# A change to a kernel

A Trainium2 kernel in Tile for eight cores. Each change is traced through the code before it is run; then its result is given, and at the end why.

## The inputs

From the reference program:

~~~python
D_MODEL = 1024
BATCH = 1
SEQ = 512
DEPTH = 2
GRID_W = 64
CTX_LEN = 256
N_MIXERS = 3
FFN_HIDDEN = -(-8 * D_MODEL // (3 * 256)) * 256
CONV_WIDTH = 3
MLA_HEADS = D_MODEL // 64
MLA_Q_LORA = 3 * D_MODEL // 4
MLA_KV_LORA = D_MODEL // 4
MLA_NOPE = 64
MLA_ROPE = 32
MLA_V = 64
DIFF_HEADS = 8
DIFF_HEAD_DIM = D_MODEL // (2 * DIFF_HEADS)
ROPE_THETA = 10000.0
NORM_EPS = 1e-6
Q_BLOCK = 128
kernel_name = 'hybrid_conv_mla_diffattn_dit_trunk'
~~~

The reference program's inputs, by name, type and shape, before any split over the cores:

~~~text
x: bfloat16 [1, 512, 1024]
c: bfloat16 [1, 1024]
ctx: bfloat16 [1, 256, 1024]
c_ctx: bfloat16 [1024]
norm_mix_g: bfloat16 [2, 1024]
norm_ffn_g: bfloat16 [2, 1024]
mod_w: bfloat16 [2, 1024, 6144]
mod_b: bfloat16 [2, 6144]
ffn_w_gate: bfloat16 [2, 1024, 2816]
ffn_w_up: bfloat16 [2, 1024, 2816]
ffn_w_down: bfloat16 [2, 2816, 1024]
conv_w_in: bfloat16 [1, 1024, 3072]
conv_k: bfloat16 [1, 3, 1024]
conv_b: bfloat16 [1, 1024]
conv_w_out: bfloat16 [1, 1024, 1024]
mla_w_in: bfloat16 [1, 1024, 1056]
mla_q_norm_g: bfloat16 [1, 768]
mla_w_q_up: bfloat16 [1, 768, 1536]
mla_kv_norm_g: bfloat16 [1, 256]
mla_w_kv_up: bfloat16 [1, 256, 2048]
mla_qn_nope_g: bfloat16 [1, 64]
mla_qn_rope_g: bfloat16 [1, 32]
mla_kn_nope_g: bfloat16 [1, 64]
mla_kn_rope_g: bfloat16 [1, 32]
mla_w_out: bfloat16 [1, 1024, 1024]
diff_w_in: bfloat16 [0, 1024, 3072]
diff_qn_g: bfloat16 [0, 64]
diff_kn_g: bfloat16 [0, 64]
diff_lq1: bfloat16 [0, 64]
diff_lk1: bfloat16 [0, 64]
diff_lq2: bfloat16 [0, 64]
diff_lk2: bfloat16 [0, 64]
diff_sub_g: bfloat16 [0, 128]
diff_w_out: bfloat16 [0, 1024, 1024]
~~~

## The kernel

This version passes the check below. Parts that the changes do not touch are left out, as marked.

~~~python
import ml_dtypes
import numpy as np
from concourse import bass, mybir
import concourse.tile as tile
BF = mybir.dt.bfloat16
F16 = mybir.dt.float16
F32 = mybir.dt.float32
I32 = mybir.dt.int32
ALU = mybir.AluOpType
ACT = mybir.ActivationFunctionType
AX = mybir.AxisListType
G = [list(range(8))]
N_CORES = 8
D = 1024
FS = 352
EPS = 1e-6
SC = 2.0 ** -6
MS = 64.0
MT = [(0, 128), (128, 128), (256, 96)]
def input_shard_spec():
    eight = ("core_a", "core_b", "hbm")
    return {
# ... lines 23 to 28 left out
def _rope_np():
    inv = 10000.0 ** (-np.arange(0, 16, 2, dtype=np.float32) / 16)
    row = np.repeat(np.arange(8, dtype=np.float32), 64)
    col = np.tile(np.arange(64, dtype=np.float32), 8)
# ... lines 33 to 42 left out
def kernel(tc, ins, outs):
    nc = tc.nc
    out = outs[0]
    V, S, P, PE = nc.vector, nc.scalar, nc.gpsimd, nc.tensor
# ... lines 47 to 67 left out
    ET = mybir.EngineType
    with ExitStack() as es:
# ... lines 70 to 72 left out
        psB = es.enter_context(tc.psum_pool(name="psB", bufs=2))
        es.enter_context(tc.manual_schedule(engines={ET.PE, ET.Activation, ET.DVE, ET.SP}))
        _n = [0]
        def T(shape, dt, name, tag=None, pool=sb):
            _n[0] += 1
            return pool.tile(list(shape), dt, name="%s_%d" % (name, _n[0]), tag=tag or "%s_%d" % (name, _n[0]))
        def W(shape, dt, name):
            return T(shape, dt, name, name, wk)
        def PA(shape, dt=F32):
            return T(shape, dt, "pa", "pa", psA)
        def PB(shape, dt=F32):
            return T(shape, dt, "pb", "pb", psB)
        def load(dst, src, eng=None):
            return (eng or nc.sync).dma_start(out=dst, in_=src)
        def after(load_inst, inst):
            tc.add_manual_dep(load_inst.ins, inst.ins.name, mybir.DependencyInfo(mybir.DependencyClass.Sync, mybir.DependencyReason.DATA), reason="order of loads")
        def exchange(dst, src, repeat=None, rearrange=None, stream=None):
            with tc.collective(replica_groups=G, shared_outs=[dst], sems=1, stream=stream) as cc:
                (rs,) = cc.sems
                inc = cc.remote_dma_broadcast_einops(dst, src, remote_sem=rs, repeat=repeat, rearrange=rearrange)
                cc.wait_inc(rs, inc, acquire=[dst])
        kp_ = lambda ap: ap.rearrange("(k p) n -> p k n", p=128)
        col = lambda ap: ap.rearrange("(a b) -> a b", b=1)
        rows = lambda ap: ap.rearrange("(a b) -> a b", b=128)
        xall = T([128, 6, 1024], BF, "xall", "mod1")
        crow = T([16, 128], BF, "crow")
        cstb = T([128, 576], BF, "cstb")
# ... lines 100 to 104 left out
        load(cstb[:], cst_d[:, :], nc.scalar)
        pid = nc.sync.partition_id()
        modA = T([128, 8, 256], BF, "modA", "modA")
        load(modA[:], kp_(ins["mod_w"][0, :, bass.ds(pid * 256, 256)]))
        win = T([128, 8, 3, 128], BF, "win", "win")
        def load_x(p):
            s_ = ins["x"][0, 256 * p:256 * p + 256, :] if p < 2 else ins["ctx"][0, :, :]
            for h in range(2):
                load(xall[:, 2 * p + h, :], s_[128 * h:128 * h + 128, :])
        def load_win(j):
            load(win[:, :, j, :], kp_(ins["conv_w_in"][0, :, bass.ds(pid * 128 + 1024 * j, 128)]))
        load_x(0)
        load(vrow[0:48, :], rows(ins["mod_b"][0, :]))
        load(vrow[48:64, :], ins["norm_mix_g"][:, :].rearrange("l (a b) -> (l a) b", b=128))
        load_win(1)
        load_x(1)
        load_win(2)
        load_win(0)
        load_x(2)
        load(vrow[64:80, :], ins["norm_ffn_g"][:, :].rearrange("l (a b) -> (l a) b", b=128))
        load(vrow[80:86, :], rows(ins["mla_q_norm_g"][0, :]))
        load(vrow[86:88, :], rows(ins["mla_kv_norm_g"][0, :]))
        load(vrow[88:91, :], ins["conv_k"][0, :, bass.ds(pid * 128, 128)])
        load(vrow[91:92, :], ins["conv_b"][0:1, bass.ds(pid * 128, 128)])
        modB = T([128, 8, 512], BF, "modB", "modB")
        for h in range(2):
            load(modB[:, 4 * h:4 * h + 4, :], kp_(ins["mod_w"][0, 512 * h:512 * h + 512, bass.ds(pid * 512 + 2048, 512)]))
        xl = T([96, 1024], BF, "xl", "xl")
        for p in range(2):
            load(xl[32 * p:32 * p + 32, :], ins["x"][0, bass.ds(pid * 32 + 256 * p, 32), :])
        load(xl[64:96, :], ins["ctx"][0, bass.ds(pid * 32, 32), :])
        cwo = T([128, 8, 1024], BF, "cwo", "wout")
        for h in range(8):
            load(cwo[:, h, :], ins["conv_w_out"][0, 128 * h:128 * h + 128, :])
        def load_ffn(l):
            wg = T([128, 8, FS], BF, "wg", "wg")
            wu = T([128, 8, FS], BF, "wu", "wu")
            wd = T([128, 3, 1024], BF, "wd", "wd")
            for w_, n_ in ((wg, "ffn_w_gate"), (wu, "ffn_w_up")):
                for h in range(2):
                    load(w_[:, 4 * h:4 * h + 4, :], kp_(ins[n_][l, 512 * h:512 * h + 512, :]))
            load(wd[:, 0, :], ins["ffn_w_down"][l, 0:128, :])
            load(wd[:, 1, :], ins["ffn_w_down"][l, 128:256, :])
            load(wd[0:96, 2, :], ins["ffn_w_down"][l, 256:352, :])
            return wg, wu, wd
        ffnw = {0: load_ffn(0)}
        vrow1 = T([48, 128], BF, "vrow1")
        load(vrow1[:], rows(ins["mod_b"][1, :]))
        gq = T([96, 1], BF, "gq")
        gk = T([128, 1], BF, "gk")
# ... lines 155 to 162 left out
        wq = T([128, 6, 192], BF, "wq")
        wkn = T([128, 2, 128], BF, "wkn")
        wv = T([128, 2, 128], BF, "wv")
        def late_loads(first):
            mod1 = T([128, 8, 768], BF, "mod1", "mod1")
            for h in range(8):
                l = load(mod1[:, h, :], ins["mod_w"][1, 128 * h:128 * h + 128, bass.ds(pid * 768, 768)])
                after(l, first)
            mwi = T([128, 8, 1056], BF, "mwi", "mwi")
            for h in range(8):
                load(mwi[:, h, :], ins["mla_w_in"][0, 128 * h:128 * h + 128, :])
            load(wq[:], kp_(ins["mla_w_q_up"][0, :, :]))
            for h in range(2):
                for w_, o in ((wkn, 0), (wv, 64)):
                    load(w_[:, :, 64 * h:64 * h + 64], kp_(ins["mla_w_kv_up"][0, :, 128 * h + o:128 * h + o + 64]))
            load(qcs[64:96, :, :], qcs_d[:, :].rearrange("p (a b) -> p a b", a=2))
            load(kct[64:96, :, :], kcs_d[bass.ds(pid, 1), :, :, :].rearrange("o a p n -> p (o a) n"))
            mwo = T([128, 8, 1024], BF, "mwo", "wout")
            for h in range(8):
                load(mwo[:, h, :], ins["mla_w_out"][0, 128 * h:128 * h + 128, :])
            return mod1, mwi, mwo
        idb = cstb[:, 0:128]
        bdq = cstb[0:96, 128:224]
        bdk = cstb[:, 224:352]
        idh = cstb[:, 352:480].bitcast(F16)
        rotm = cstb[0:96, 480:576].bitcast(F16)
        def const(shape, val, name, dt=BF):
            t = T(shape, dt, name)
            P.memset(t[:], val)
            return t
        epst = const([128, 1], EPS, "epst", F32)
        on1024 = const([128, 128], 1.0 / 1024, "on1024")
        zb = [const([128, 258], 0.0, "zb", F32) for _ in range(3)]
        on256 = const([128, 128], 1.0 / 256, "on256")
        on32 = const([96, 128], 1.0 / 32, "on32")
        epsQ = const([128, 32], EPS * 0.75 * 1024 / 128, "epsQ")
        epsKV = const([128, 32], EPS * 256 / 128, "epsKV")
        eps32 = const([96, 32], EPS, "eps32")
        qT = [T([97, 512], F16, "qT") for _ in range(2)]
        kT = [T([97, 768], F16, "kT") for _ in range(2)]
        Va = T([128, 6, 2, 128], F16, "Va")
        P.memset(Va[:, :, 0, 64:128], 1.0)
        P.memset(Va[:, :, 1, 0:64], 1.0)
# ... lines 206 to 209 left out
        def newton(x, shape, tag):
# ... lines 211 to 224 left out
            return r[:]
        def lnexp_rsqrt(x, shape, tag, scale=1.0, bias=True):
            l = W(shape, F32, tag)
            S.activation(l[:], x, ACT.Ln, bias=epst[0:shape[0], 0:1] if bias else 0.0, scale=scale)
            S.activation(l[:], l[:], ACT.Exp, scale=-0.5)
            return l
        def table(silu):
            S.preload_act_table_set("silu_and_others" if silu else "natural_log_exp_and_others")
        def mm(out, lhsT, rhs, k, n):
            return PE.matmul(out, lhsT=lhsT, rhs=rhs, start=(k == 0), stop=(k == n - 1))
        table(True)
# ... lines 236 to 239 left out
        table(False)
        def modvec(w, nch, name):
            loc = T([128, nch * 2], F32, name + "l")
            full = T([128, 8, nch * 2], F32, name + "f")
            ps = PB([128, nch * 2])
            for j in range(nch):
                for k in range(8):
                    mm(ps[:, 2 * j:2 * j + 2], w[:, k, 128 * j:128 * j + 128], scT[:, k, :], k, 8)
            S.copy(loc[:], ps[:])
            exchange(full[:], loc[:], repeat="R p f -> S p R f")
            return full
# ... lines 251 to 256 left out
        def gain(vec, gcol, name):
            o = T([128, 8, 2], F32, name)
            for s_ in range(2):
                V.scalar_tensor_tensor(o[:, :, s_], vec[:, :, s_], 1.0, gcol, ALU.add, ALU.mult)
            return o
        def bc(vec, p, n=32):
            return vec[:, :, p // 2:p // 2 + 1].to_broadcast([128, 8, n])
        fA = modvec(modA, 2, "mA")
        ss = T([128, 6], F32, "ss")
        diag = T([128, 6, 128], F16, "diag")
        def stats(p):
            i = 2 * p
            j1 = W([128, 1024], BF, "junkA")
            S.activation(j1[:], xall[:, i, :], ACT.Square, accum_out=ss[:, i:i + 1])
            j2 = W([128, 1024], BF, "junkV")
            V.tensor_tensor_reduce(j2[:], xall[:, i + 1, :], xall[:, i + 1, :], 1.0, 0.0, ALU.mult, ALU.add, ss[:, i + 1:i + 2])
            r = lnexp_rsqrt(ss[:, i:i + 2], [128, 2], "rxw%d" % p, scale=1.0 / 1024)
            for q in range(2):
                V.tensor_scalar(diag[:, i + q, :], idh, r[:, q:q + 1], None, ALU.mult)
        aT = [T([128, 8, 256], F16, "aT", "af%d" % p) for p in range(3)]
        ptx = {}
        def trans(p, b):
            pt = PA([128, 2, 256])
            for k2 in range(2):
                for q in range(2):
                    k = 2 * b + k2
                    PE.matmul(pt[:, k2, 128 * q:128 * q + 128], lhsT=xall[:, 2 * p + q, 128 * k:128 * k + 128], rhs=diag[:, 2 * p + q, :], start=True, stop=True)
            ptx[p, b] = pt
        def evac(p, b):
            s_ = p // 2
            for k2 in range(2):
                k = 2 * b + k2
                if b % 2 == 0:
                    S.activation(aT[p][:, k, :], ptx[p, b][:, k2, :], ACT.Identity, bias=sh0[:, k, s_:s_ + 1], scale=G0[:, k, s_:s_ + 1])
                else:
                    V.tensor_scalar(aT[p][:, k, :], ptx[p, b][:, k2, :], G0[:, k, s_:s_ + 1], sh0[:, k, s_:s_ + 1], ALU.mult, ALU.add)
        vT = T([128, 128], F32, "vT")
        pcon, rby = {}, []
        def w_in(p):
            pcon[p] = (PA([128, 2, 256]), PA([128, 256]))
            for j, o in ((1, pcon[p][0][:, 0, :]), (2, pcon[p][0][:, 1, :]), (0, pcon[p][1][:])):
                for k in range(8):
                    mm(o, win[:, k, j, :], aT[p][:, k, :], k, 8)
        def conv(p):
            pcu, pb_ = pcon[p]
            csb = W([128, 256], F32, "csb")
            S.copy(csb[:], pcu[:, 0, :])
            z = zb[p]
            V.tensor_tensor(z[:, 1:257], csb[:], pcu[:, 1, :], ALU.mult)
            if p == 0:
                hs = T([128, 1], F32, "hs")
                V.tensor_copy(hs[:], ph[:, 0:1])
                V.tensor_tensor(z[:, 257:258], hs[:], ph[:, 1:2], ALU.mult)
            elif p == 1:
                V.tensor_copy(z[:, 0:1], zb[0][:, 256:257])
            y = W([128, 256], F32, "y")
            S.activation(y[:], z[:, 0:256], ACT.Identity, bias=cb, scale=ck[0])
            V.scalar_tensor_tensor(y[:], z[:, 1:257], ck[1], y[:], ALU.mult, ALU.add)
            V.scalar_tensor_tensor(y[:], z[:, 2:258], ck[2], y[:], ALU.mult, ALU.add)
            by = T([128, 8, 32], F16, "by")
            V.scalar_tensor_tensor(by[:].rearrange("p s i -> p (s i)"), y[:], SC, pb_[:], ALU.mult, ALU.mult)
            rb = T([128, 8, 32], F16, "rb")
            exchange(rb[:], by[:], rearrange="R p S f -> S p R f", stream="p%d" % p)
            rby.append(rb)
        stats(0)
        pv = PB([128, 128], BF)
        PE.transpose(pv[0:128, 0:64], vrow[0:64, :], idb[0:64, 0:64])
        V.tensor_copy(vT[:, 0:64], pv[:, 0:64])
        mA = addbias(fA, 2, vT[:, 0:16], "mA")
        sh0 = mA[:, 0:8, :]
        G0 = gain(mA[:, 8:16, :], vT[:, V_MIX:V_MIX + 8], "G0")
        for b in range(4):
            trans(0, b)
        for b in range(4):
            evac(0, b)
        stats(1)
        for b in range(4):
            trans(1, b)
        w_in(0)
        for b in range(4):
            evac(1, b)
        stats(2)
        ph = PB([128, 2])
        for jj in (1, 2):
            for k in range(8):
                mm(ph[:, jj - 1:jj], win[:, k, jj, :], aT[1][:, k, 0:1], k, 8)
        pv2 = PB([128, 128], BF)
        PE.transpose(pv2[:], vrow[:], idb)
        V.tensor_copy(vT[:, 64:128], pv2[:, 64:128])
        ck = [vT[:, V_CK + j:V_CK + j + 1] for j in range(3)]
        cb = vT[:, V_CB:V_CB + 1]
        conv(0)
        for b in range(4):
            trans(2, b)
        w_in(1)
        for b in range(4):
            evac(2, b)
        conv(1)
        fB = modvec(modB, 4, "mB")
        w_in(2)
        px = PA([128, 8, 96], BF)
        for k in range(8):
            PE.transpose(px[:, k, :], xl[:, 128 * k:128 * k + 128], idb[0:96, 0:96])
        h0 = [T([128, 8, 32], F32, "h0", "h0%d" % i) for i in range(3)]
        for p in range(3):
            S.copy(h0[p][:], px[:, :, 32 * p:32 * p + 32])
        mB = addbias(fB, 4, vT[:, 16:48], "mB")
        g1 = T([128, 8, 2], F32, "g1")
        V.tensor_scalar(g1[:], mB[:, 0:8, :], 1.0 / SC, None, ALU.mult)
        S0 = mB[:, 8:16, :]
        G0f = gain(mB[:, 16:24, :], vT[:, V_FFN:V_FFN + 8], "G0f")
        g2 = T([128, 8, 2], F32, "g2")
        n = 32
        def resid(h, ps, gate, name, tag=None):
            t = W([128, 8, n], F32, "rs")
            V.tensor_tensor(t[:], ps[:], gate, ALU.mult)
            o = T([128, 8, n], F32, name, tag)
            V.tensor_tensor(o[:], t[:], h[:], ALU.add)
            return o
        class NormMod:
            def __init__(self, h, gE, p):
                self.p = p
                self.sq = W([128, 8, n], BF, "sq%d" % p)
# ... lines 380 to 382 left out
            def mms(self):
                self.pm = PB([128, n])
                for k in range(8):
                    mm(self.pm[:], on1024[:], self.sq[:, k, :], k, 8)
            def out(self, sE, name, newt=False):
                if newt:
                    x = W([128, n], F32, "nnx")
                    V.tensor_scalar(x[:], self.pm[:], EPS, None, ALU.add)
                    r = newton(x[:], [128, n], "nn")
                else:
                    r = lnexp_rsqrt(self.pm[:], [128, n], "nnl")[:]
                V.tensor_tensor(self.hg[:], self.hg[:], r.unsqueeze(1).to_broadcast([128, 8, n]), ALU.mult)
                a = T([128, 8, n], F16, name, "%s_%d" % (name, self.p))
                V.tensor_tensor(a[:], self.hg[:], sE, ALU.add)
                return a
        def proj_local(w, rhs_k):
            ps = PA([128, 8, n])
            for m in range(8):
                for k in range(8):
                    mm(ps[:, m, :], w[:, k, 128 * m:128 * m + 128], rhs_k(k), k, 8)
            return ps
        class FFN:
            def __init__(self, l, p, a):
                self.l, self.p = l, p
                self.af = T([128, 8, 8 * n], F16, "af", "af%d" % p)
                exchange(self.af[:], a[:].rearrange("p k n -> p (k n)"), repeat="R p f -> S p R f", stream="p%d" % p)
                self.afv = self.af[:].rearrange("p r (k n) -> p r k n", k=8)
                self.act = T([128, 3, 8 * n], F16, "act", "act%d" % p)
                self.part = T([128, 8, 8, n], F16, "part", "part%d" % p)
                self.ps = {}
                self.first = None
            def proj(self, m, which):
                w = ffnw[self.l][which]
                m0, mw = MT[m]
                ps = PA([128, 8, n])
                for k in range(8):
                    i = mm(ps[0:mw], w[:, k, m0:m0 + mw], self.afv[:, :, k, :], k, 8)
                    self.first = self.first or i
                self.ps[which] = ps
            def gu(self, m):
                mw = MT[m][1]
                sg = W([128, 8, n], F32, "sg%d" % (m % 2))
                S.activation(sg[0:mw], self.ps[0][0:mw], ACT.Silu)
                f = lambda t: t[0:mw].rearrange("p r n -> p (r n)")
                V.scalar_tensor_tensor(self.act[0:mw, m, :], f(self.ps[1]), SC, f(sg), ALU.mult, ALU.mult)
            def gateup(self, m):
                self.proj(m, 0)
                self.proj(m, 1)
                self.gu(m)
            def down(self, b, eng):
                wd = ffnw[self.l][2]
                pd = PA([128, 2, 8 * n])
                for m2 in range(2):
                    m = 2 * b + m2
                    for k, (k0, kw) in enumerate(MT):
                        mm(pd[:, m2, :], wd[0:kw, k, 128 * m:128 * m + 128], self.act[0:kw, k, :], k, 3)
                o = self.part[:, :, 2 * b:2 * b + 2, :]
                i = pd[:].rearrange("p m (s n) -> p s m n", s=8)
                if eng is S:
                    S.copy(o, i)
                else:
                    V.tensor_copy(o, i)
            def send(self):
                self.rp = T([128, 8, 8 * n], F16, "rp", "rp%d" % self.p)
                exchange(self.rp[:], self.part[:].rearrange("p s m n -> p s (m n)"), rearrange="R p S f -> S p R f", stream="p%d" % self.p)
            def reduce(self):
                pr = PA([128, 8, n])
                for r in range(8):
                    mm(pr[:].rearrange("p k n -> p (k n)"), idh, self.rp[:, r, :], r, 8)
                return pr
        h1, f = [None] * 3, [None] * 3
        ps0 = proj_local(cwo, lambda k: rby[0][:, k, :])
        h1[0] = resid(h0[0], ps0, bc(g1, 0), "h1", "h10")
        nr0 = NormMod(h1[0], bc(G0f, 0), 0)
        ps1 = proj_local(cwo, lambda k: rby[1][:, k, :])
        nr0.mms()
        a = nr0.out(bc(S0, 0), "a0")
        f[0] = FFN(0, 0, a)
        conv(2)
        h1[1] = resid(h0[1], ps1, bc(g1, 1), "h1", "h11")
        nr1 = NormMod(h1[1], bc(G0f, 1), 1)
        nr1.mms()
        a = nr1.out(bc(S0, 1), "a0")
        f[1] = FFN(0, 1, a)
        ps2 = proj_local(cwo, lambda k: rby[2][:, k, :])
        h1[2] = resid(h0[2], ps2, bc(g1, 2), "h1", "h12")
        nr2 = NormMod(h1[2], bc(G0f, 2), 2)
        f[0].proj(0, 0)
        nr2.mms()
        a = nr2.out(bc(S0, 2), "a0")
        f[2] = FFN(0, 2, a)
        table(True)
        f[0].proj(0, 1)
        f[0].gu(0)
        f[0].gateup(1)
        f[0].gateup(2)
        mod1, mwi, mwo = late_loads(f[0].first)
        for b in range(4):
            f[0].down(b, (S, V)[b % 2])
        f[0].send()
        V.tensor_scalar(g2[:], mB[:, 24:32, :], 1.0 / SC, None, ALU.mult)
        v1 = PB([128, 48], BF)
        PE.transpose(v1[:], vrow1[:], idb[0:48, 0:48])
        vT1 = T([128, 48], F32, "vT1")
        S.copy(vT1[:], v1[:])
        gq32 = T([96, 1], F32, "gq32")
        gk32 = T([128, 1], F32, "gk32")
        gkr32 = T([96, 1], F32, "gkr32")
        S.copy(gq32[:], gq[:])
        S.copy(gk32[:], gk[:])
        S.copy(gkr32[64:96], gkr[64:96])
# ... lines 494 to 497 left out
        class Latents:
            def __init__(self, p, a1):
                self.p = p
                self.q = 192 if p < 2 else 0
# ... lines 502 to 512 left out
            def post(self):
                q = self.q
                self.sk = W([96, 32], BF, "sqK")
                S.activation(self.sk[64:96], self.pk[64:96], ACT.Square)
                self.sq = W([128, 256], BF, "sqL")
                S.activation(self.sq[:, 0:q + 64], self.pl[:], ACT.Square)
                self.lg = W([128, 256], F32, "lg")
                V.tensor_tensor(self.lg[:, 0:q + 64], self.pl[:], gL[:, 192 - q:256], ALU.mult)
            def norms(self, newt=False):
                q, sq, sk = self.q, self.sq, self.sk
                pm = PA([128, 96])
                PE.matmul(pm[:, 0:32], lhsT=on32[64:96, :], rhs=sk[64:96, :], start=True, stop=False)
                PE.matmul(pm[:, 0:32], lhsT=on32[64:96, :], rhs=eps32[64:96, :], start=False, stop=True)
                for m in range(2):
                    PE.matmul(pm[:, 32:64], lhsT=on256[:], rhs=sq[:, q + 32 * m:q + 32 * m + 32], start=(m == 0), stop=False)
                PE.matmul(pm[:, 32:64], lhsT=on256[:], rhs=epsKV[:], start=False, stop=True)
                w_ = 64
                if q:
                    w_ = 96
                    for m in range(6):
                        PE.matmul(pm[:, 64:96], lhsT=on1024[:], rhs=sq[:, 32 * m:32 * m + 32], start=(m == 0), stop=False)
                    PE.matmul(pm[:, 64:96], lhsT=on1024[:], rhs=epsQ[:], start=False, stop=True)
                if newt:
                    r = newton(pm[:, 0:w_], [128, w_], "nw%d" % w_)
                else:
                    r = lnexp_rsqrt(pm[:, 0:w_], [128, w_], "nl%d" % w_, bias=False)[:]
                lg, lt = self.lg, lts[self.p]
                self.kn = W([96, 32], F16, "kn")
                dst = self.kn[64:96] if q else lt[64:96, 64:96]
                V.scalar_tensor_tensor(dst, self.pk[64:96], gkr32[64:96, 0:1], r[64:96, 0:32], ALU.mult, ALU.mult)
                c3 = lambda ap, m: ap.rearrange("p (m n) -> p m n", m=m)
                V.tensor_tensor(c3(lt[:, q:q + 64], 2), c3(lg[:, q:q + 64], 2), r[:, 32:64].unsqueeze(1).to_broadcast([128, 2, 32]), ALU.mult)
                if q:
                    V.tensor_tensor(c3(lt[:, 0:192], 6), c3(lg[:, 0:192], 6), r[:, 64:96].unsqueeze(1).to_broadcast([128, 6, 32]), ALU.mult)
            def send(self):
                p, q, lt = self.p, self.q, lts[self.p]
                if q:
                    kn = self.kn
                    prk = PB([96, 32])
                    PE.matmul(prk[64:96, :], lhsT=rotm[64:96, 64:96], rhs=kn[64:96, :], start=True, stop=True)
                    k1 = W([96, 32], F32, "k1")
                    V.tensor_tensor(k1[64:96], kn[64:96], kct[64:96, p, 0:32], ALU.mult)
                    k2 = W([96, 32], F32, "k2")
                    V.tensor_tensor(k2[64:96], prk[64:96], kct[64:96, p, 32:64], ALU.mult)
                    V.tensor_tensor(lt[64:96, 256:288], k1[64:96], k2[64:96], ALU.add)
                rl = T([128, 8, q + 96], F16, "rl", ("modB", "win", "rlc")[p])
                exchange(rl[:], lt[:], repeat="R p f -> S p R f", stream="p%d" % p)
                rL.append(rl)
        class QK:
            def __init__(self, p):
                self.p = p
                self.q = 192 if p < 2 else 0
                self.qs = slice(256 * p, 256 * p + 256)
            def k_mm(self):
                p, q, rl = self.p, self.q, rL[self.p]
                self.pkn = PA([128, 8, 32])
                for k in range(2):
                    mm(self.pkn[:], wkn[:, k, :], rl[:, :, q + 32 * k:q + 32 * k + 32], k, 2)
                self.sqk = W([128, 256], BF, "sqk")
                S.activation(self.sqk[:], self.pkn[:].rearrange("p r n -> p (r n)"), ACT.Square)
                self.kvc = W([128, 2, 256], F16, "kvc%d" % p)
                for k in range(2):
                    V.tensor_copy(self.kvc[:, k, :].rearrange("p (r n) -> p r n", r=8), rl[:, :, q + 32 * k:q + 32 * k + 32])
            def k_norm(self):
                pm = PA([128, 256])
                PE.matmul(pm[:], lhsT=bdk, rhs=self.sqk[:], start=True, stop=True)
                self.rk = lnexp_rsqrt(pm[:], [128, 256], "junkV")
            def k_out(self):
                p, q, qs = self.p, self.q, self.qs
                for h in range(2):
                    hs_ = slice(64 * h, 64 * h + 64)
                    V.scalar_tensor_tensor(kT[h][0:64, qs], self.pkn[hs_].rearrange("p r n -> p (r n)"), gk32[hs_, 0:1], self.rk[hs_, :], ALU.mult, ALU.mult)
                    V.tensor_copy(kT[h][64:96, qs].rearrange("p (r n) -> p r n", r=8), rL[p][64:96, :, q + 64:q + 96])
            def v(self):
                p = self.p
                pvv = PA([128, 2, 128])
                for t in range(2):
                    for k in range(2):
                        mm(pvv[:, t, :], self.kvc[:, k, 128 * t:128 * t + 128], wv[:, k, :], k, 2)
                S.copy(Va[:, 2 * p:2 * p + 2, 0, 0:64], pvv[:, :, 0:64])
                S.copy(Va[:, 2 * p:2 * p + 2, 1, 64:128], pvv[:, :, 64:128])
            def q_mm(self):
                rl = rL[self.p]
                self.pq = PA([96, 2, 256])
                for h in range(2):
                    for k in range(6):
                        mm(self.pq[:, h, :].rearrange("p (r n) -> p r n", r=8), wq[:, k, 96 * h:96 * h + 96], rl[:, :, 32 * k:32 * k + 32], k, 6)
                self.sqq = W([96, 512], BF, "sqq")
                S.activation(self.sqq[:], self.pq[:].rearrange("p h n -> p (h n)"), ACT.Square)
            def q_norm(self):
                pm = PA([96, 512])
                PE.matmul(pm[:], lhsT=bdq, rhs=self.sqq[:], start=True, stop=True)
                self.rq = lnexp_rsqrt(pm[:], [96, 512], "junkA")
            def q_out(self):
                for h in range(2):
                    V.scalar_tensor_tensor(qT[h][0:96, self.qs], self.pq[:, h, :], gq32[:, 0:1], self.rq[:, 256 * h:256 * h + 256], ALU.mult, ALU.mult)
            def q_rope(self):
                qs = self.qs
                prq = PA([96, 2, 256])
                for h in range(2):
                    PE.matmul(prq[:, h, :], lhsT=rotm, rhs=qT[h][0:96, qs], start=True, stop=True)
                for h in range(2):
                    t1 = W([96, 256], F32, "csb")
                    V.tensor_tensor(t1[64:96], prq[64:96, h, :], qcs[64:96, 1, qs], ALU.mult)
                    t2 = W([96, 256], F32, "y")
                    V.tensor_tensor(t2[64:96], qT[h][64:96, qs], qcs[64:96, 0, qs], ALU.mult)
                    V.tensor_tensor(qT[h][64:96, qs], t1[64:96], t2[64:96], ALU.add)
        h2 = [None] * 3
        def chain_a(p):
            pr = f[p].reduce()
            h2[p] = resid(h1[p], pr, bc(g2, p), "h2", "h0%d" % p)
            return NormMod(h2[p], bc(G1f, p), p)
        f[1].gateup(0)
        fM = modvec(mod1, 6, "m1")
        f[1].proj(1, 0)
        m1 = addbias(fM, 6, vT1[:], "m1")
        S1 = m1[:, 0:8, :]
        G1f = gain(m1[:, 8:16, :], vT[:, V_MIX + 8:V_MIX + 16], "G1f")
        nr = chain_a(0)
        f[1].proj(1, 1)
        f[1].gu(1)
        nr.mms()
        f[1].gateup(2)
        a = nr.out(bc(S1, 0), "a1", newt=True)
        for b in range(2):
            f[1].down(b, S)
        la = Latents(0, a)
        la.post()
        for b in range(2, 4):
            f[1].down(b, S)
        f[1].send()
        la.norms(newt=True)
        f[2].gateup(0)
        la.send()
        f[2].proj(1, 0)
        nr = chain_a(1)
        f[2].proj(1, 1)
        f[2].gu(1)
        nr.mms()
        f[2].gateup(2)
        table(False)
        a = nr.out(bc(S1, 1), "a1")
        qk = [QK(p) for p in range(3)]
        f[2].down(0, S)
        qk[0].k_mm()
        f[2].down(1, S)
        la = Latents(1, a)
        la.post()
        f[2].down(2, S)
        la.norms()
        f[2].down(3, V)
        f[2].send()
        la.send()
        ffnw[1] = load_ffn(1)
        qk[0].q_mm()
        qk[0].k_norm()
        qk[0].q_norm()
        qk[0].k_out()
        qk[0].q_out()
        qk[0].v()
        qk[0].q_rope()
        nr = chain_a(2)
        qk[1].k_mm()
        qk[1].q_mm()
        nr.mms()
        a = nr.out(bc(S1, 2), "a1")
        qk[1].k_norm()
        la = Latents(2, a)
        qk[1].k_out()
        la.post()
        qk[1].q_norm()
        la.norms()
        la.send()
        qk[1].q_out()
        qk[1].v()
        qk[1].q_rope()
        SCALE = 96.0 ** -0.5
        nm = T([128, 2, 2, 4], F32, "nm")
        def smax_lat(p, h):
            for t in (2 * p, 2 * p + 1):
                ps = PA([128, 512])
                PE.matmul(ps[:], lhsT=qT[h][0:96, 128 * t:128 * t + 128], rhs=kT[h][0:96, 0:512], start=True, stop=True)
                V.tensor_reduce(nm[:, 0, h, t:t + 1], ps[:], AX.X, ALU.max, negate=True)
        def smax_ctx(p, h):
            ps = PA([128, 2, 256])
            for t2 in range(2):
                t = 2 * p + t2
                PE.matmul(ps[:, t2, :], lhsT=qT[h][0:96, 128 * t:128 * t + 128], rhs=kT[h][0:96, 512:768], start=True, stop=True)
            V.tensor_reduce(nm[:, 1, h, 2 * p:2 * p + 2], ps[:], AX.X, ALU.max, negate=True)
        def rowmax(p, h):
            pmr = PB([97, 256])
            for t2 in range(2):
                t = 2 * p + t2
                V.tensor_scalar(nmz[h][t][:, 96:97], nm[:, 0, h, t:t + 1], nm[:, 1, h, t:t + 1], 1.0 / MS, ALU.min, ALU.mult)
                PE.matmul(pmr[:, 128 * t2:128 * t2 + 128], lhsT=nmz[h][t][:], rhs=idh, start=True, stop=True)
            V.tensor_copy(qT[h][96:97, 256 * p:256 * p + 256], pmr[96:97, :])
        oTs = [T([128, 8, 32], F16, "oT") for _ in range(2)]
        class Attend:
            def __init__(self, p, h):
                self.p, self.h = p, h
                qs = slice(256 * p, 256 * p + 256)
                self.pes = []
                for g in range(3):
# ... lines 716 to 721 left out
                    self.pes.append(pe)
            def pv(self):
                p, h = self.p, self.h
                po = PB([128, 256])
                for kt in range(6):
                    mm(po[:], Va[:, kt, h, :], self.pes[kt // 2][:, kt % 2, :], kt, 6)
                osl = slice(64 * h, 64 * h + 64)
                ssl = slice(64 - 64 * h, 128 - 64 * h)
                ri = W([128, 256], F32, "ri")
                S.activation(ri[osl, :], po[ssl, :], ACT.Ln)
                S.activation(ri[osl, :], ri[osl, :], ACT.Exp, scale=-1.0)
                V.tensor_tensor(oTs[p][osl].rearrange("p r n -> p (r n)"), po[osl, :], ri[osl, :], ALU.mult)
        def exch_o(p):
            ro = T([128, 8, 32], F16, "ro")
            exchange(ro[:], oTs[p][:], rearrange="R p S f -> S p R f", stream="p%d" % p)
            return ro
        h3, fL, ros = [None] * 2, [None] * 2, [None] * 2
        def mid_a(p):
            ps = proj_local(mwo, lambda k: ros[p][:, k, :])
            h3[p] = resid(h2[p], ps, bc(m1[:, 16:24, :], 0), "h3", "h1%d" % p)
            return NormMod(h3[p], bc(G1ff, 0), p)
        def tail(p, f_):
            pr = f_.reduce()
            t = W([128, 8, 32], F32, "rs")
            V.tensor_tensor(t[:], pr[:], bc(g2s, 0), ALU.mult)
            hb = T([128, 8, 32], BF, "hb", "hb")
            V.tensor_tensor(hb[:], t[:], h3[p][:], ALU.add)
            pt = PA([32, 1024], BF)
            for k in range(8):
                PE.transpose(pt[:, 128 * k:128 * k + 128], hb[:, k, :], idb)
            fo = T([32, 1024], BF, "fo", "xl")
            S.copy(fo[:, 0:512], pt[:, 0:512])
            V.tensor_copy(fo[:, 512:1024], pt[:, 512:1024])
            rf = T([32, 8, 1024], BF, "rf", ("mwi", "mod1")[p])
            exchange(rf[:], fo[:], repeat="R p f -> S p R f", stream="p%d" % p)
            nc.sync.dma_start(out=out[0, 256 * p:256 * p + 256, :].rearrange("(r i) d -> i r d", r=8), in_=rf[:])
        for h in range(2):
            smax_lat(0, h)
        qk[2].k_mm()
        qk[2].k_norm()
        qk[2].k_out()
        qk[2].v()
        for h in range(2):
            smax_ctx(0, h)
        for h in range(2):
            rowmax(0, h)
        at0 = Attend(0, 0)
        smax_lat(1, 0)
        smax_ctx(1, 0)
        at1 = Attend(0, 1)
        at0.pv()
        smax_lat(1, 1)
        smax_ctx(1, 1)
        at1.pv()
        ros[0] = exch_o(0)
        for h in range(2):
            rowmax(1, h)
        G1ff = gain(m1[:, 32:40, :], vT[:, V_FFN + 8:V_FFN + 16], "G1ff")
        g2s = T([128, 8, 2], F32, "g2s")
        V.tensor_scalar(g2s[:], m1[:, 40:48, :], 1.0 / SC, None, ALU.mult)
        at0 = Attend(1, 0)
        at1 = Attend(1, 1)
        at0.pv()
        nr = mid_a(0)
        at1.pv()
        ros[1] = exch_o(1)
        nr.mms()
        fL[0] = FFN(1, 0, nr.out(bc(m1[:, 24:32, :], 0), "a1f"))
        nr = mid_a(1)
        nr.mms()
        fL[1] = FFN(1, 1, nr.out(bc(m1[:, 24:32, :], 0), "a1f"))
        table(True)
        f0, f1 = fL
        for m in range(3):
            f0.gateup(m)
        for b in range(4):
            f0.down(b, (S, V)[b % 2])
        f0.send()
        f1.gateup(0)
        f1.gateup(1)
        tail(0, f0)
        f1.gateup(2)
        for b in range(4):
            f1.down(b, (S, V)[b % 2])
        f1.send()
        tail(1, f1)
~~~

## The check

Each version is built for the chip and then run in the instruction-level simulator with its race detector on. The run must end, and the outputs must be finite and agree with the reference within bounds. A version can fail by a data race, a semaphore race, a deadlock, NaN or inf, wrong values, a read of memory that it has not written, or a refusal by the build. The simulator fills memory that was never written with NaN and refuses most reads of bytes that still belong to an earlier tile. Tile gives a tile its slot at its first write; tiles of one tag take their slots in the order in which the code first writes them, while other ready work may be reordered; a deadlock over slots is found when the kernel is built.

## Change 1, to the kernel above

~~~diff
--- before.py
+++ after.py
@@ -82,8 +82,14 @@
             return T(shape, dt, "pa", "pa", psA)
         def PB(shape, dt=F32):
             return T(shape, dt, "pb", "pb", psB)
-        def load(dst, src, eng=None):
-            return (eng or nc.sync).dma_start(out=dst, in_=src)
+        big = []
+        def load(dst, src, eng=None, deep=0):
+            l = (eng or nc.sync).dma_start(out=dst, in_=src)
+            if deep:
+                if len(big) >= deep:
+                    after(l, big[-deep])
+                big.append(l)
+            return l
         def after(load_inst, inst):
             tc.add_manual_dep(load_inst.ins, inst.ins.name, mybir.DependencyInfo(mybir.DependencyClass.Sync, mybir.DependencyReason.DATA), reason="order of loads")
         def exchange(dst, src, repeat=None, rearrange=None, stream=None):
@@ -116,8 +122,8 @@
         load_x(0)
         load(vrow[0:48, :], rows(ins["mod_b"][0, :]))
         load(vrow[48:64, :], ins["norm_mix_g"][:, :].rearrange("l (a b) -> (l a) b", b=128))
+        load_x(1)
         load_win(1)
-        load_x(1)
         load_win(2)
         load_win(0)
         load_x(2)
@@ -127,25 +133,25 @@
         load(vrow[88:91, :], ins["conv_k"][0, :, bass.ds(pid * 128, 128)])
         load(vrow[91:92, :], ins["conv_b"][0:1, bass.ds(pid * 128, 128)])
         modB = T([128, 8, 512], BF, "modB", "modB")
-        for h in range(2):
-            load(modB[:, 4 * h:4 * h + 4, :], kp_(ins["mod_w"][0, 512 * h:512 * h + 512, bass.ds(pid * 512 + 2048, 512)]))
+        for h in range(4):
+            load(modB[:, 2 * h:2 * h + 2, :], kp_(ins["mod_w"][0, 256 * h:256 * h + 256, bass.ds(pid * 512 + 2048, 512)]), deep=3)
         xl = T([96, 1024], BF, "xl", "xl")
         for p in range(2):
             load(xl[32 * p:32 * p + 32, :], ins["x"][0, bass.ds(pid * 32 + 256 * p, 32), :])
         load(xl[64:96, :], ins["ctx"][0, bass.ds(pid * 32, 32), :])
         cwo = T([128, 8, 1024], BF, "cwo", "wout")
         for h in range(8):
-            load(cwo[:, h, :], ins["conv_w_out"][0, 128 * h:128 * h + 128, :])
+            load(cwo[:, h, :], ins["conv_w_out"][0, 128 * h:128 * h + 128, :], deep=4)
         def load_ffn(l):
             wg = T([128, 8, FS], BF, "wg", "wg")
             wu = T([128, 8, FS], BF, "wu", "wu")
             wd = T([128, 3, 1024], BF, "wd", "wd")
             for w_, n_ in ((wg, "ffn_w_gate"), (wu, "ffn_w_up")):
                 for h in range(2):
-                    load(w_[:, 4 * h:4 * h + 4, :], kp_(ins[n_][l, 512 * h:512 * h + 512, :]))
-            load(wd[:, 0, :], ins["ffn_w_down"][l, 0:128, :])
-            load(wd[:, 1, :], ins["ffn_w_down"][l, 128:256, :])
-            load(wd[0:96, 2, :], ins["ffn_w_down"][l, 256:352, :])
+                    load(w_[:, 4 * h:4 * h + 4, :], kp_(ins[n_][l, 512 * h:512 * h + 512, :]), deep=3)
+            load(wd[:, 0, :], ins["ffn_w_down"][l, 0:128, :], deep=3)
+            load(wd[:, 1, :], ins["ffn_w_down"][l, 128:256, :], deep=3)
+            load(wd[0:96, 2, :], ins["ffn_w_down"][l, 256:352, :], deep=3)
             return wg, wu, wd
         ffnw = {0: load_ffn(0)}
         vrow1 = T([48, 128], BF, "vrow1")
@@ -166,11 +172,12 @@
         def late_loads(first):
             mod1 = T([128, 8, 768], BF, "mod1", "mod1")
             for h in range(8):
-                l = load(mod1[:, h, :], ins["mod_w"][1, 128 * h:128 * h + 128, bass.ds(pid * 768, 768)])
-                after(l, first)
+                l = load(mod1[:, h, :], ins["mod_w"][1, 128 * h:128 * h + 128, bass.ds(pid * 768, 768)], deep=3)
+                if h < 3:
+                    after(l, first)
             mwi = T([128, 8, 1056], BF, "mwi", "mwi")
             for h in range(8):
-                load(mwi[:, h, :], ins["mla_w_in"][0, 128 * h:128 * h + 128, :])
+                load(mwi[:, h, :], ins["mla_w_in"][0, 128 * h:128 * h + 128, :], deep=3)
             load(wq[:], kp_(ins["mla_w_q_up"][0, :, :]))
             for h in range(2):
                 for w_, o in ((wkn, 0), (wv, 64)):
@@ -179,7 +186,7 @@
             load(kct[64:96, :, :], kcs_d[bass.ds(pid, 1), :, :, :].rearrange("o a p n -> p (o a) n"))
             mwo = T([128, 8, 1024], BF, "mwo", "wout")
             for h in range(8):
-                load(mwo[:, h, :], ins["mla_w_out"][0, 128 * h:128 * h + 128, :])
+                load(mwo[:, h, :], ins["mla_w_out"][0, 128 * h:128 * h + 128, :], deep=3)
             return mod1, mwi, mwo
         idb = cstb[:, 0:128]
         bdq = cstb[0:96, 128:224]
@@ -191,6 +198,7 @@
             P.memset(t[:], val)
             return t
         epst = const([128, 1], EPS, "epst", F32)
+        c40 = const([128, 1], 40.0, "c40", F32)
         on1024 = const([128, 128], 1.0 / 1024, "on1024")
         zb = [const([128, 258], 0.0, "zb", F32) for _ in range(3)]
         on256 = const([128, 128], 1.0 / 256, "on256")
@@ -327,13 +335,16 @@
         G0 = gain(mA[:, 8:16, :], vT[:, V_MIX:V_MIX + 8], "G0")
         for b in range(4):
             trans(0, b)
+        stats(1)
         for b in range(4):
             evac(0, b)
-        stats(1)
-        for b in range(4):
+        for b in range(2):
             trans(1, b)
         w_in(0)
-        for b in range(4):
+        for b in range(2):
+            evac(1, b)
+        for b in range(2, 4):
+            trans(1, b)
             evac(1, b)
         stats(2)
         ph = PB([128, 2])
@@ -346,9 +357,9 @@
         ck = [vT[:, V_CK + j:V_CK + j + 1] for j in range(3)]
         cb = vT[:, V_CB:V_CB + 1]
         conv(0)
+        w_in(1)
         for b in range(4):
             trans(2, b)
-        w_in(1)
         for b in range(4):
             evac(2, b)
         conv(1)
@@ -408,7 +419,8 @@
                 exchange(self.af[:], a[:].rearrange("p k n -> p (k n)"), repeat="R p f -> S p R f", stream="p%d" % p)
                 self.afv = self.af[:].rearrange("p r (k n) -> p r k n", k=8)
                 self.act = T([128, 3, 8 * n], F16, "act", "act%d" % p)
-                self.part = T([128, 8, 8, n], F16, "part", "part%d" % p)
+                if l == 0:
+                    self.part = T([128, 8, 8, n], F16, "part", "part%d" % p)
                 self.ps = {}
                 self.first = None
             def proj(self, m, which):
@@ -419,16 +431,38 @@
                     i = mm(ps[0:mw], w[:, k, m0:m0 + mw], self.afv[:, :, k, :], k, 8)
                     self.first = self.first or i
                 self.ps[which] = ps
+            def gu_exp(self, m):
+                mw = MT[m][1]
+                e = W([128, 8, n], F32, "sg%d" % (m % 2))
+                S.activation(e[0:mw], self.ps[0][0:mw], ACT.Relu, bias=c40[0:mw, 0:1])
+                S.activation(e[0:mw], e[0:mw], ACT.Exp, bias=c40[0:mw, 0:1], scale=-1.0)
+                S.activation(e[0:mw], e[0:mw], ACT.Ln, bias=1.0)
+                S.activation(e[0:mw], e[0:mw], ACT.Exp, scale=-1.0)
+                f = lambda t: t[0:mw].rearrange("p r n -> p (r n)")
+                V.scalar_tensor_tensor(f(e), f(self.ps[0]), -40.0, f(e), ALU.max, ALU.mult)
+                V.scalar_tensor_tensor(self.act[0:mw, m, :], f(self.ps[1]), SC, f(e), ALU.mult, ALU.mult)
             def gu(self, m):
                 mw = MT[m][1]
                 sg = W([128, 8, n], F32, "sg%d" % (m % 2))
                 S.activation(sg[0:mw], self.ps[0][0:mw], ACT.Silu)
                 f = lambda t: t[0:mw].rearrange("p r n -> p (r n)")
                 V.scalar_tensor_tensor(self.act[0:mw, m, :], f(self.ps[1]), SC, f(sg), ALU.mult, ALU.mult)
-            def gateup(self, m):
+            def gateup(self, m, exp=False):
                 self.proj(m, 0)
                 self.proj(m, 1)
-                self.gu(m)
+                if exp:
+                    self.gu_exp(m)
+                else:
+                    self.gu(m)
+            def down1(self, m, eng):
+                wd = ffnw[self.l][2]
+                pd = PA([128, 8, n])
+                for k, (k0, kw) in enumerate(MT):
+                    mm(pd[:].rearrange("p s n -> p (s n)"), wd[0:kw, k, 128 * m:128 * m + 128], self.act[0:kw, k, :], k, 3)
+                if eng is S:
+                    S.copy(self.part[:, :, m, :], pd[:])
+                else:
+                    V.tensor_copy(self.part[:, :, m, :], pd[:])
             def down(self, b, eng):
                 wd = ffnw[self.l][2]
                 pd = PA([128, 2, 8 * n])
@@ -458,24 +492,22 @@
         nr0.mms()
         a = nr0.out(bc(S0, 0), "a0")
         f[0] = FFN(0, 0, a)
-        conv(2)
         h1[1] = resid(h0[1], ps1, bc(g1, 1), "h1", "h11")
         nr1 = NormMod(h1[1], bc(G0f, 1), 1)
+        conv(2)
         nr1.mms()
         a = nr1.out(bc(S0, 1), "a0")
         f[1] = FFN(0, 1, a)
+        table(True)
+        f[0].gateup(0)
         ps2 = proj_local(cwo, lambda k: rby[2][:, k, :])
+        f[0].gateup(1)
         h1[2] = resid(h0[2], ps2, bc(g1, 2), "h1", "h12")
         nr2 = NormMod(h1[2], bc(G0f, 2), 2)
-        f[0].proj(0, 0)
         nr2.mms()
-        a = nr2.out(bc(S0, 2), "a0")
+        f[0].gateup(2)
+        a = nr2.out(bc(S0, 2), "a0", newt=True)
         f[2] = FFN(0, 2, a)
-        table(True)
-        f[0].proj(0, 1)
-        f[0].gu(0)
-        f[0].gateup(1)
-        f[0].gateup(2)
         mod1, mwi, mwo = late_loads(f[0].first)
         for b in range(4):
             f[0].down(b, (S, V)[b % 2])
@@ -622,69 +654,75 @@
             pr = f[p].reduce()
             h2[p] = resid(h1[p], pr, bc(g2, p), "h2", "h0%d" % p)
             return NormMod(h2[p], bc(G1f, p), p)
+        fM = modvec(mod1, 6, "m1")
         f[1].gateup(0)
-        fM = modvec(mod1, 6, "m1")
-        f[1].proj(1, 0)
         m1 = addbias(fM, 6, vT1[:], "m1")
         S1 = m1[:, 0:8, :]
         G1f = gain(m1[:, 8:16, :], vT[:, V_MIX + 8:V_MIX + 16], "G1f")
+        f[1].proj(1, 0)
         nr = chain_a(0)
         f[1].proj(1, 1)
         f[1].gu(1)
         nr.mms()
-        f[1].gateup(2)
+        f[1].proj(2, 0)
         a = nr.out(bc(S1, 0), "a1", newt=True)
-        for b in range(2):
-            f[1].down(b, S)
+        f[1].proj(2, 1)
+        f[1].gu(2)
+        table(False)
         la = Latents(0, a)
         la.post()
-        for b in range(2, 4):
-            f[1].down(b, S)
+        f[1].down(0, S)
+        f[1].down(1, V)
+        la.norms()
+        f[1].down(2, S)
+        f[1].down1(6, S)
+        f[1].down1(7, V)
         f[1].send()
-        la.norms(newt=True)
-        f[2].gateup(0)
         la.send()
+        qk = [QK(p) for p in range(3)]
+        f[2].gateup(0, True)
         f[2].proj(1, 0)
         nr = chain_a(1)
         f[2].proj(1, 1)
-        f[2].gu(1)
         nr.mms()
-        f[2].gateup(2)
-        table(False)
+        f[2].gu_exp(1)
         a = nr.out(bc(S1, 1), "a1")
-        qk = [QK(p) for p in range(3)]
-        f[2].down(0, S)
         qk[0].k_mm()
-        f[2].down(1, S)
+        qk[0].k_norm()
+        qk[0].q_mm()
+        qk[0].q_norm()
+        f[2].proj(2, 0)
         la = Latents(1, a)
         la.post()
+        f[2].proj(2, 1)
+        f[2].gu_exp(2)
+        la.norms()
+        qk[0].k_out()
+        qk[0].v()
+        f[2].down(0, S)
+        la.send()
+        qk[0].q_out()
+        f[2].down(1, S)
+        qk[0].q_rope()
         f[2].down(2, S)
-        la.norms()
-        f[2].down(3, V)
+        f[2].down1(6, S)
+        f[2].down1(7, V)
         f[2].send()
-        la.send()
         ffnw[1] = load_ffn(1)
-        qk[0].q_mm()
-        qk[0].k_norm()
-        qk[0].q_norm()
-        qk[0].k_out()
-        qk[0].q_out()
-        qk[0].v()
-        qk[0].q_rope()
-        nr = chain_a(2)
         qk[1].k_mm()
         qk[1].q_mm()
+        qk[1].k_norm()
+        qk[1].k_out()
+        nr = chain_a(2)
+        qk[1].v()
         nr.mms()
         a = nr.out(bc(S1, 2), "a1")
-        qk[1].k_norm()
+        qk[1].q_norm()
+        qk[1].q_out()
         la = Latents(2, a)
-        qk[1].k_out()
         la.post()
-        qk[1].q_norm()
         la.norms()
         la.send()
-        qk[1].q_out()
-        qk[1].v()
         qk[1].q_rope()
         SCALE = 96.0 ** -0.5
         nm = T([128, 2, 2, 4], F32, "nm")
@@ -740,68 +778,102 @@
             ps = proj_local(mwo, lambda k: ros[p][:, k, :])
             h3[p] = resid(h2[p], ps, bc(m1[:, 16:24, :], 0), "h3", "h1%d" % p)
             return NormMod(h3[p], bc(G1ff, 0), p)
-        def tail(p, f_):
-            pr = f_.reduce()
-            t = W([128, 8, 32], F32, "rs")
-            V.tensor_tensor(t[:], pr[:], bc(g2s, 0), ALU.mult)
-            hb = T([128, 8, 32], BF, "hb", "hb")
-            V.tensor_tensor(hb[:], t[:], h3[p][:], ALU.add)
-            pt = PA([32, 1024], BF)
-            for k in range(8):
-                PE.transpose(pt[:, 128 * k:128 * k + 128], hb[:, k, :], idb)
-            fo = T([32, 1024], BF, "fo", "xl")
-            S.copy(fo[:, 0:512], pt[:, 0:512])
-            V.tensor_copy(fo[:, 512:1024], pt[:, 512:1024])
-            rf = T([32, 8, 1024], BF, "rf", ("mwi", "mod1")[p])
-            exchange(rf[:], fo[:], repeat="R p f -> S p R f", stream="p%d" % p)
-            nc.sync.dma_start(out=out[0, 256 * p:256 * p + 256, :].rearrange("(r i) d -> i r d", r=8), in_=rf[:])
-        for h in range(2):
-            smax_lat(0, h)
+        idf = T([128, 128], F32, "idf")
+        gateR = T([128, 1024], F32, "gateR", "modB")
+        def gate_rows():
+            g16 = T([128, 8], F16, "g16")
+            V.tensor_copy(g16[:], m1[:, 40:48, 0])
+            gb = T([128, 8, 128], F16, "gb", "xl")
+            S.copy(gb[:], g16[:].unsqueeze(2).to_broadcast([128, 8, 128]))
+            for c in range(2):
+                pg = PA([128, 4, 128])
+                for m in range(4):
+                    PE.matmul(pg[:, m, :], lhsT=gb[:, 4 * c + m, :], rhs=idh, start=True, stop=True)
+                S.copy(gateR[:, 512 * c:512 * c + 512], pg[:].rearrange("p m d -> p (m d)"))
+            V.tensor_copy(idf[:], idb)
+        h3x, h3T = [None] * 2, [None] * 2
+        def resid_cols(p):
+            h3x[p] = T([128, 8, 32], F32, "h3x")
+            exchange(h3x[p][:], h3[p][:], rearrange="R p S f -> S p R f")
+        def resid_turn(p):
+            h3T[p] = T([128, 2, 128], F32, "h3T")
+            pt = PA([128, 2, 128])
+            for tt in range(2):
+                PE.transpose(pt[:, tt, :], h3x[p][:, 4 * tt:4 * tt + 4, :].rearrange("p r n -> p (r n)"), idf[:])
+            S.copy(h3T[p][:], pt[:])
+        class Out:
+            def __init__(self, f_, tt):
+                self.f, self.tt, self.st = f_, tt, "p%d" % ((2 * f_.p + tt) % 3)
+                wd = ffnw[1][2]
+                part = T([128, 8, 128], F16, "part", "partT%d" % tt)
+                for c in range(2):
+                    pd = PA([128, 512])
+                    for k, (k0, kw) in enumerate(MT):
+                        mm(pd[:], f_.act[0:kw, k, 128 * tt:128 * tt + 128], wd[0:kw, k, 512 * c:512 * c + 512], k, 3)
+                    V.tensor_tensor(part[:, 4 * c:4 * c + 4, :].rearrange("p s d -> p (s d)"), pd[:], gateR[:, 512 * c:512 * c + 512], ALU.mult)
+                self.rp = T([128, 8, 128], F16, "rp", (("part2", "rp2"), ("af2", "mod1"))[f_.p][tt])
+                exchange(self.rp[:], part[:], rearrange="R p S f -> S p R f", stream=self.st)
+            def finish(self):
+                p, tt = self.f.p, self.tt
+                pr = PB([128, 128])
+                for r in range(8):
+                    mm(pr[:], idh, self.rp[:, r, :], r, 8)
+                fo = T([128, 128], BF, "fo", "fo%d" % tt)
+                V.scalar_tensor_tensor(fo[:], pr[:], 1.0 / SC, h3T[p][:, tt, :], ALU.mult, ALU.add)
+                rf = T([128, 8, 128], BF, "rf", ("part", "rp")[tt] + "%d" % p)
+                exchange(rf[:], fo[:], repeat="R p f -> S p R f", stream=self.st)
+                r0 = 256 * p + 128 * tt
+                nc.sync.dma_start(out=out[0, r0:r0 + 128, :], in_=rf[:].rearrange("p r d -> p (r d)"))
+        for p in range(2):
+            for h in range(2):
+                smax_lat(p, h)
         qk[2].k_mm()
         qk[2].k_norm()
         qk[2].k_out()
         qk[2].v()
-        for h in range(2):
-            smax_ctx(0, h)
-        for h in range(2):
-            rowmax(0, h)
-        at0 = Attend(0, 0)
-        smax_lat(1, 0)
+        smax_ctx(0, 0)
+        rowmax(0, 0)
+        smax_ctx(0, 1)
+        a00 = Attend(0, 0)
+        rowmax(0, 1)
         smax_ctx(1, 0)
-        at1 = Attend(0, 1)
-        at0.pv()
-        smax_lat(1, 1)
+        a01 = Attend(0, 1)
+        a00.pv()
+        rowmax(1, 0)
         smax_ctx(1, 1)
-        at1.pv()
+        a10 = Attend(1, 0)
+        a01.pv()
         ros[0] = exch_o(0)
-        for h in range(2):
-            rowmax(1, h)
+        rowmax(1, 1)
+        a11 = Attend(1, 1)
+        a10.pv()
         G1ff = gain(m1[:, 32:40, :], vT[:, V_FFN + 8:V_FFN + 16], "G1ff")
-        g2s = T([128, 8, 2], F32, "g2s")
-        V.tensor_scalar(g2s[:], m1[:, 40:48, :], 1.0 / SC, None, ALU.mult)
-        at0 = Attend(1, 0)
-        at1 = Attend(1, 1)
-        at0.pv()
         nr = mid_a(0)
-        at1.pv()
+        a11.pv()
         ros[1] = exch_o(1)
         nr.mms()
         fL[0] = FFN(1, 0, nr.out(bc(m1[:, 24:32, :], 0), "a1f"))
+        resid_cols(0)
         nr = mid_a(1)
         nr.mms()
         fL[1] = FFN(1, 1, nr.out(bc(m1[:, 24:32, :], 0), "a1f"))
+        resid_cols(1)
         table(True)
         f0, f1 = fL
-        for m in range(3):
-            f0.gateup(m)
-        for b in range(4):
-            f0.down(b, (S, V)[b % 2])
-        f0.send()
+        f0.gateup(0)
+        gate_rows()
+        f0.gateup(1)
+        f0.gateup(2)
+        resid_turn(0)
+        resid_turn(1)
+        o0 = Out(f0, 0)
+        o1 = Out(f0, 1)
         f1.gateup(0)
+        o0.finish()
         f1.gateup(1)
-        tail(0, f0)
+        o1.finish()
         f1.gateup(2)
-        for b in range(4):
-            f1.down(b, (S, V)[b % 2])
-        f1.send()
-        tail(1, f1)
+        o2 = Out(f1, 0)
+        o3 = Out(f1, 1)
+        o2.finish()
+        o3.finish()
~~~

### Trace

1. The hunks, in order.
   - `load` gains `deep`. The list `big` chains a load to the one `deep` places back, through `after` (SP queue, DMA semaphores).
   - `load_x(1)` moves before `load_win(1)`. modB is loaded in four pieces. cwo, FFN, mod1, mwi and mwo loads become `deep`, and `after(l, first)` is kept for h < 3.
   - `c40` is a new [128,1] F32 constant.
   - `stats`, `trans`, `evac` and `w_in` are reordered (psA banks, aT, diag).
   - `part` is allocated only for l == 0. `gu_exp`, `gateup(exp)` and `down1` are new (wk tags sg0/sg1, psA).
   - `conv(2)`, `gateup` and `table(True)` move, and the third a0 norm uses Newton.
   - The middle phase is reordered, with `table(False)` earlier.
   - `tail` is replaced by `gate_rows`, `resid_cols`, `resid_turn` and `Out` (tags modB, xl, partT, part2, rp2, af2, mod1, part0/1, rp0/1). Attention is reordered.

2. Can the load chain close a cycle? The first modB piece finds `len(big)` 0, the fourth waits on `big[-3]`, which is piece 0, and cwo h=0 waits on `big[-4]`, again modB piece 0. `big.append(l)` follows the lookup, so every edge points to an earlier load in SP order. A mod1 load with h = 3 waits on mod1 h = 0, which waits on `first`; dropping the direct edge loses nothing. `f[0].first` is set in `f[0].gateup(0)`, before `late_loads`. `after` is defined before any deep call runs. The modB pieces cover rows 256h to 256h+255 into k = 2h and 2h+1, so all eight k. The Trainium skill's DMA page says completion is known only by the full semaphore count; the edges are of class `Sync`, so they are such waits. No cycle.

3. PSUM, first phase. The psA buffer count is left out. In the old order four `trans(1, b)` tiles plus two of `w_in(0)` were written ahead of the first `evac(1, b)`, so there are likely 6; psB takes 2 of the 8 banks, so psA is at most 6. New order: trans(0) 4, evacuated; trans(1,0..1) 2 plus pcon[0] 2 makes 4; evac leaves 2; each later trans/evac pair peaks at 3; conv(0) frees pcon[0]. `w_in(1)` 2 plus trans(2) 4 makes 6, and all four are evacuated before the next psA write. pcon[2] 2, px, then ps0: at most 4. gateup(0), ps2 and gateup(1): at most 3. None exceeds 6.

4. Data order in that phase. `w_in(0)` reads aT[0], filled by evac(0). `ph` reads aT[1] for all k after evac(1, 3). `w_in(1)` comes after those. `evac(0)` reads sh0 and G0, both assigned above it. `stats(1)` moved ahead of evac(0) needs only xall and idh. `conv(2)` still precedes `ps2`, which reads rby[2]. Closed.

5. Activation tables. From `table(True)` before `f[0].gateup(0)` to `table(False)` after `f[1].gu(2)`, does a Ln or Exp run? `nr2.out` now has `newt=True`, `nr.out(bc(S1, 0), "a1", newt=True)` also, and the rest are copies, Square and Silu. After `table(False)`, `la.norms()` uses Ln/Exp and f[2] uses only `gateup(0, True)` and `gu_exp`. No Silu falls there. `table(True)` comes after both mid_a norms.

6. `gu_exp` numbers. u = max(x+40, 0); exp(40−u) = exp(−max(x,−40)) ≤ e^40 ≈ 2.4e17, finite in fp32. `Ln` with bias 1.0 gives ln(1+e^−x), and `Exp` with scale −1 gives sigmoid. Then max(x,−40)·sigmoid is silu; below −40 the true value is near 0 and so is this one. At large x, ln(1) = 0 gives sigmoid 1. Is the bias 1.0 legal? The ScalarE page of the Trainium skill lets scale and bias be immediates. `c40[0:mw, 0:1]` is written by `P.memset`. The DVE lines each take one PSUM input (`self.ps[0]` or `self.ps[1]`) and one SBUF input, both starting at partition 0. Legal.

7. PSUM, middle phase. `proj(1,0)` 1, chain_a pr 2, `proj(1,1)` at most 2. Latents' `__init__` is left out; pl and pk are two names. The densest place: pkn and pq of qk[0] (2), `proj(2, 0)` 3, Latents(1) pl 4 (pk is a `PB` tile), post drops pl to 3, `proj(2, 1)` 4. `gu_exp(2)` frees 2, then the pm of norms makes 3. k_out frees pkn, `v` takes one, q_out frees pq, q_rope takes one. Under 6 even if pl had stayed.

8. Are wk tiles overwritten too soon? rk ("junkV") is written in `qk[0].k_norm` and read in `k_out`; rq ("junkA") is written in q_norm and read in q_out. Between them come Latents(1).post (sqK, sqL, lg), gu_exp (sg0) and norms (nl96, kn): other tags. csb and y are taken only by q_rope. Is kn of p=0 overwritten before send? `la.send()` for p=0 precedes la(1).norms. rL[0] is appended before `qk[0].k_mm`, and rL[1] before `qk[1].k_mm`.

9. `part` completeness for f[1] and f[2]: down 0, 1, 2 write m = 0..5, and down1 writes m = 6 and 7, `self.part[:, :, m, :]` being [128,8,32] like `pd`. FFN(1, ·) has no part and never calls `down` or `send`. `load_ffn(1)` follows the last use of ffnw[0].

10. Attention. `rowmax(0,0)` reads nm[:,0] from `smax_lat` and nm[:,1] from `smax_ctx(0, 0)`, both earlier; likewise (0,1), (1,0), (1,1). Each Attend follows its rowmax. The lines of its loop are left out; live sets are a00+a01, a01+a10, a10+a11, never above two, each pv ahead of the next Attend of the same h. Both halves of oTs[0] are written before `exch_o(0)`, and those of oTs[1] before `exch_o(1)`.

11. The new ending, indices. Act columns are (r n), so tt takes ranks 4tt..4tt+3. `pd` is [128 tokens, 512 features], 2048 bytes, one bank. gb[p, m, i] = gate of feature 128m+p, and the product with idh gives pg[i, m, d] = that gate at feature 128m+d on every row: gateR is right. After the exchange, rp[tok, R, d] holds this core's feature chunk from each hidden shard R, and eight identity matmuls sum them. h3x[d, R, n] comes from h3_R[:, own chunk, n]; its slice 4tt..4tt+3 transposed is [tok, d], the same layout. `1.0 / SC` undoes the scale in act. The last exchange gives rf[tok, R, d], and (r d) is feature order, at rows 256p + 128tt. Correct.

12. Ending, legality and first writes. The transpose is F32 in, F32 identity, F32 PSUM out. `idf` is written at the end of `gate_rows`, before `resid_turn`. pg's four `start=True` groups use disjoint columns and nothing accumulates later, so clearing bits does no harm, as the PSUM page of the Trainium skill says that data survives. DVE lines have at most one PSUM input each.

13. Ending, slots. gateR (4096 B) follows rl0 in modB (8192 B), whose readers are all in qk[0]. gb follows xl. rp of o0/o1 takes part2/rp2 after f[2]'s send and reduce; o2 takes af2 after f[2]'s projections; o3 takes mod1 after fM. rf takes part0, rp0, part1 and rp1, all past their sends and reduces. partT0 of o2 waits on o0's exchange, which needs only part and rp. Is there a cycle? finish(o0) is issued before o2, and every core runs the same order. Streams p0, p1, p2, p0 keep one order per stream, and resid_cols use the default one after modvec's. How `tc.collective` shares semaphores is not visible; nothing printed conflicts.

14. Space: new are h3x 2048, h3T 2048, partT 4096, idf 512, fo 512 and a few small ones, against hb 512 and the Newton nw96 tiles (1920) removed and the mod1 slot 4096 smaller without the old `rf`: about 2.6 KiB. Tags in left-out lines prevent a total.

15. Forecast: no printed line gives a fault. The riskiest new access is the reuse of old tags as remote destinations, closed by `shared_outs=[dst]` on tiles whose last readers come earlier. Remaining risk: the unseen space total and collective semaphores. A pass is expected.

Verdict before the run: it passes the check (chance of passing: 77 in 100).

### Result

The version passed the check.

## Why change 1 passed

A near version produced NaN or inf:

~~~text
concourse.bass_interp.WorkerFailure: Worker process crashed during simulation: 1 (exit code 1), 2 (exit code 1), 3 (exit code 1), 4 (exit code 1), 5 (exit code 1), 6 (exit code 1), 7 (exit code 1), 8 (exit code 1)
Worker 1 raised bass_rust.NonfiniteError: dt.float32@pa_221_1364_set:[[256, 128], [1, 256]]_acted has 2 nonfinite elements, 0.006103515625%
(The other workers' errors are in this exception's `raised`, and on stderr.)
~~~

From that version to this one:

~~~diff
--- before.py
+++ after.py
@@ -199,4 +199,5 @@
             return t
         epst = const([128, 1], EPS, "epst", F32)
+        c40 = const([128, 1], 40.0, "c40", F32)
         on1024 = const([128, 128], 1.0 / 1024, "on1024")
         zb = [const([128, 258], 0.0, "zb", F32) for _ in range(3)]
@@ -434,9 +435,10 @@
                 mw = MT[m][1]
                 e = W([128, 8, n], F32, "sg%d" % (m % 2))
-                S.activation(e[0:mw], self.ps[0][0:mw], ACT.Exp, scale=-1.0)
+                S.activation(e[0:mw], self.ps[0][0:mw], ACT.Relu, bias=c40[0:mw, 0:1])
+                S.activation(e[0:mw], e[0:mw], ACT.Exp, bias=c40[0:mw, 0:1], scale=-1.0)
                 S.activation(e[0:mw], e[0:mw], ACT.Ln, bias=1.0)
                 S.activation(e[0:mw], e[0:mw], ACT.Exp, scale=-1.0)
                 f = lambda t: t[0:mw].rearrange("p r n -> p (r n)")
-                V.tensor_tensor(f(e), f(self.ps[0]), f(e), ALU.mult)
+                V.scalar_tensor_tensor(f(e), f(self.ps[0]), -40.0, f(e), ALU.max, ALU.mult)
                 V.scalar_tensor_tensor(self.act[0:mw, m, :], f(self.ps[1]), SC, f(e), ALU.mult, ALU.mult)
             def gu(self, m):
~~~

The likeliest break is `gu_exp`, which builds Silu from Exp and Ln so that it can run after `table(False)`.

In the near version the first step was `S.activation(e[0:mw], self.ps[0][0:mw], ACT.Exp, scale=-1.0)`, straight from a PSUM gate tile. The message names an fp32 `pa` tile of 128 by 256 after activation, with 2 nonfinite elements: 2 of 32768 is 0.0061%. Only this chain and its constant differ between the two versions, and the clamped one passed, so two gate values lay below about -88.7, where exp(-x) passes the fp32 maximum. The 128 rows fit m = 0 or 1; the message does not name the call.

Now `ACT.Relu, bias=c40[0:mw, 0:1]` forms max(x+40, 0). The next `ACT.Exp` with bias 40 and scale -1.0 gives exp(-max(x, -40)), at most about 2.4e17. Ln and the second Exp stay finite. The line with `-40.0, f(e), ALU.max, ALU.mult` clamps the factor too, so the product below -40 is about -1.7e-16, where true Silu is as negligible.

The rule comes from the task's check and this message: a nonfinite activation result stops the run, even if later steps might return it to 0. What the chip would make of the unclamped form is not run.

The trace in hindsight. The forecast was right, and step 6 decided it by bounding the first Exp.

Step 4 is false in "needs only xall and idh": `stats` also reads `epst`, through `lnexp_rsqrt`.
Step 8 is false in "csb and y are taken only by q_rope": `conv` takes both.

The psA count of 6 was inferred from the old order. The `Latents` and `Attend` steps rested on left-out lines. The pass settles the two open doubts, the space total and the collective semaphores, for this build and simulator run only.

To carry over. When Silu is rebuilt from Exp and Ln, bound the argument of the first Exp at its most negative input, because an overflow there fails the check even if later steps might absorb it.
